# Two-layer sequence model with retention, RWKV, feed-forward and attention branches

A Trainium2 kernel in Tile, and a series of changes to it. Each change is traced through the code, then its result is given.

The kernel runs L = 2 rounds of `layer1` (RWKV, retention, `fox_part`, gated feed-forward) and `layer2` (attention kinds A, B, C and D), with the activations kept in `xT`, and ends in a normalised output. Weights stream from HBM through `load_chunk`, which splits each chunk into an F32R high part and low part; `mm3` then multiplies split operands with three accumulating matmuls. TensorE writes PSUM tiles from the pools `psm`, `pss` and `psr`, and VectorE and ScalarE read them back into SBUF tiles that rotate by tag. Tile orders every read and write from the traced accesses and hands a slot on only when all accesses of its earlier tile are done.

## The inputs

The reference program's inputs, by name, type and shape:

~~~text
x: float32 [1, 256, 1024]
mix_norm: float32 [2, 1024]
w_in: float32 [2, 1024, 5892]
ret_gn: float32 [2, 256]
fox_q_norm: float32 [2, 64]
fox_k_norm: float32 [2, 64]
fox_f_bias: float32 [2, 4]
rwkv_mu: float32 [2, 1024]
rwkv_w0: float32 [2, 256]
rwkv_w2: float32 [2, 64, 256]
rwkv_a0: float32 [2, 256]
rwkv_a2: float32 [2, 64, 256]
rwkv_g2: float32 [2, 128, 256]
rwkv_k_k: float32 [2, 256]
rwkv_k_a: float32 [2, 256]
rwkv_r_k: float32 [2, 256]
rwkv_gn: float32 [2, 256]
p_ret: float32 [2, 256, 1024]
p_fox: float32 [2, 256, 1024]
p_rwkv: float32 [2, 256, 1024]
w_out: float32 [2, 1024, 1024]
ffn_norm: float32 [2, 1024]
w_gate_up: float32 [2, 1024, 5632]
w_down: float32 [2, 2816, 1024]
norm_g_2: float32 [2, 1024]
w_in_2: float32 [2, 1024, 3328]
w_out_2: float32 [2, 1024, 1024]
qn_a_2: float32 [2, 64]
kn_a_2: float32 [2, 64]
sink_b_2: float32 [2, 4]
rpb_c_2: float32 [2, 4, 15, 31]
lam_q1_2: float32 [2, 32]
lam_k1_2: float32 [2, 32]
lam_q2_2: float32 [2, 32]
lam_k2_2: float32 [2, 32]
subln_d_2: float32 [2, 64]
final_g_2: float32 [1024]
~~~

## The kernel

This version passes the check below. Parts that the changes do not touch are left out, as marked.

~~~python
import math
from contextlib import ExitStack
import numpy as np
import concourse.bass as bass
import concourse.tile as tile
from concourse import mybir
F32 = mybir.dt.float32
F32R = mybir.dt.float32r
I32 = mybir.dt.int32
AF = mybir.ActivationFunctionType
ALU = mybir.AluOpType
AX = mybir.AxisListType
PSUM = bass.MemoryType.PSUM
P = 128
S = 256
D = 1024
KT = D // P
L = 2
HD = 64
D_FF = 2816
NFF = D_FF // P
CH = 1024
CHMAX = CH
RW_BUFS = {"r10": 7, "r11": 7, "sh": 4, "lth": 1, "lsg": 1, "q2": 8, "q4": 5, "cp": 2, "df": 1, "sel": 1, "xe": 1, "pd": 2, "st": 3}
T2_BUFS = {"t1k": 3, "t2k": 3, "t4k": 3, "s384": 2, "v": 2, "sg": 1}
NEG = -1e30
NORM_EPS = 1e-6
E_HALF = math.exp(-0.5)
RET0, FOX0, RWK0, GAT0 = 0, 1024, 1796, 2820
RW_PERM = np.concatenate([
# ... lines 31 to 33 left out
GQ = np.concatenate([np.arange(h * HD, (h + 1) * HD) for h in (0, 2, 1, 3)])
def _constants():
    p = np.arange(P)
    c = {}
    c["ident"] = np.eye(P)
    c["ones"] = np.ones((P, P))
    c["bones"] = (p[:, None] // 64 == p[None, :] // 64).astype(np.float64)
# ... lines 41 to 58 left out
    def tab(pos, inv):
        ang = (pos.astype(np.float32)[:, None] * inv.astype(np.float32)[None, :]).astype(np.float32)
        return np.cos(ang.astype(np.float64)), np.sin(ang.astype(np.float64))
    def full(parts):
        cs = np.concatenate([np.concatenate([a, a], axis=1) for a, _ in parts], axis=1)
        sn = np.concatenate([np.concatenate([-b, b], axis=1) for _, b in parts], axis=1)
        return [np.concatenate([z[:P], z[P:]], axis=1) for z in (cs, sn)]
    def inv(d):
        return np.power(np.float32(10000.0), -(np.arange(0, d, 2).astype(np.float32) / np.float32(d)))
# ... lines 68 to 72 left out
def _slices(widths):
    out, o = {}, 0
    for n, w in widths:
        out[n] = (o, w)
        o += w
    return out, o
C_W = [("ident", 128), ("ones", 128),
# ... lines 80 to 83 left out
C_SL, C_N = _slices(C_W)
C_CUT = {"main": (0, C_SL["bones"][0]), "one": (C_SL["bones"][0], C_SL["cosax"][0]), "two": (C_SL["mask3"][0], C_N)}
# ... lines 86 to 88 left out
LORA_N = 512
P2_W = [("normg", 8), ("qn", 64), ("kn", 64), ("sink", 4), ("lam", 128), ("subln", 64)]
P2_SL, P2_N = _slices(P2_W)
def stream1_sizes():
    e = [CH] * 8
    e += [CH] * 8
    e += [CH] * 4 + [520] * 4
    e += [CH] * (24 + 6 + 8 + 44)
    e += [CH, 896, 896] * 8
    return e
def stream2_sizes(last):
    e = [CH] * (12 + 8 + 4 + 2)
    return e + ([CH] * 8 if last else [768] * 8 + [CH] * 2)
def build(tc, A, out, tap=None):
    nc = tc.nc
    ctx = ExitStack()
    with ctx:
        _body(tc, nc, ctx, A, out, tap)
def _body(tc, nc, ctx, A, out, tap):
    V, ACT, G, PE = nc.vector, nc.scalar, nc.gpsimd, nc.tensor
    MUL, ADD, SUB, MAX = ALU.mult, ALU.add, ALU.subtract, ALU.max
    main = ctx.enter_context(tc.tile_pool(name="main", bufs=1))
    wraw = ctx.enter_context(tc.tile_pool(name="wraw", bufs=3))
    wsp = ctx.enter_context(tc.tile_pool(name="wsp", bufs=3))
    small = ctx.enter_context(tc.tile_pool(name="small", bufs=4))
    psm = ctx.enter_context(tc.tile_pool(name="psm", bufs=3, space=PSUM))
    pss = ctx.enter_context(tc.tile_pool(name="pss", bufs=3, space=PSUM))
    psr = ctx.enter_context(tc.tile_pool(name="psr", bufs=2, space=PSUM))
    def T(name, ap):
        if tap is not None:
            tap(tc, name, ap)
    p1t = main.tile([P, P1_N], F32, name="p1t", tag="par", bufs=2)
    nc.sync.dma_start(out=p1t, in_=A["p1"][0])
    xT = main.tile([P, KT, S], F32, name="xT")
    cst = {}
    def load_const(n):
        a, b = C_CUT[n]
        t = main.tile([P, b - a], F32, name=f"cst_{n}", tag="cst_main" if n == "main" else "cst")
        nc.sync.dma_start(out=t, in_=A["cst"][:, a:b])
        cst.pop("one", None)
        cst[n] = (t, a, b)
    def C(n):
        o, w = C_SL[n]
        for t, a, b in cst.values():
            if a <= o < b:
                return t[:, o - a:o - a + w]
    def copy(eng, o, i):
        if eng is ACT:
            ACT.copy(out=o, in_=i)
        else:
            eng.tensor_copy(o, i)
    cursor = {"i": 0, "off": 0, "src": None, "sizes": None}
    ahead = []
    def open_stream(src, sizes):
        cursor.update(i=0, off=0, src=src, sizes=sizes)
    def chunk():
        return ahead.pop(0) if ahead else load_chunk()
    def load_chunk(parts=1, between=None):
        e = cursor["sizes"][cursor["i"]]
        o = cursor["off"]
        cursor["i"] += 1
        cursor["off"] += P * e
        raw = wraw.tile([P, CHMAX], F32, name="raw", tag="raw")
        hi = wsp.tile([P, CHMAX], F32R, name="whi", tag="whi", bufs=3)
        lo = wsp.tile([P, CHMAX], F32R, name="wlo", tag="wlo")
        src = cursor["src"][o:o + P * e].rearrange("(p e) -> p e", p=P)
        for i in range(parts):
            sl = slice(i * e // parts, (i + 1) * e // parts)
            nc.sync.dma_start(out=raw[:, sl], in_=src[:, sl])
            ACT.copy(out=hi[:, sl], in_=raw[:, sl])
            V.tensor_sub(lo[:, sl], raw[:, sl], hi[:, sl].bitcast(F32))
            if between is not None and i == 0:
                between()
        return hi[:, :e], lo[:, :e]
    def mm3(ps, a, b, first, last):
        (ah, al), (bh, bl) = a, b
        PE.matmul(ps, lhsT=ah, rhs=bh, start=first, stop=False)
        PE.matmul(ps, lhsT=ah, rhs=bl, start=False, stop=False)
        PE.matmul(ps, lhsT=al, rhs=bh, start=False, stop=last)
    def fm_tile(ps, xop):
        fm_tiles([ps], xop, KT)
    def fm_tiles(pst, xop, cut):
        chs = [[z.rearrange("p (k m) -> p k m", k=KT) for z in chunk()] for _ in pst]
        for ks in (range(cut), range(cut, KT)):
            for ps, ch in zip(pst, chs):
                for k in ks:
                    mm3(ps, (ch[0][:, k], ch[1][:, k]), (xop[0][:, k], xop[1][:, k]), k == 0, k == KT - 1)
    def tm_block(pst, xop, n, kper):
        for c0 in range(0, KT, kper):
            ch = [z.rearrange("p (k m) -> p k m", k=kper) for z in chunk()]
            for kk in range(kper):
                k = c0 + kk
                for tt in range(2):
                    tsl = slice(tt * P, (tt + 1) * P)
                    mm3(pst[tt][:, :n], (xop[0][:, k, tsl], xop[1][:, k, tsl]), (ch[0][:, kk], ch[1][:, kk]),
                        k == 0, k == KT - 1)
    def mmt(name="mm"):
        return psm.tile([P, 512], F32, name=name, tag="mm")
    def smt(name="sm"):
        return pss.tile([P, 512], F32, name=name, tag="sm")
    class Tags:
        def __init__(self, pool, bufs):
            self.pool, self.bufs = pool, bufs
        def tile(self, shape, dt, name, tag):
            return self.pool.tile(shape, dt, name=name, tag=tag, bufs=self.bufs[tag])
    def srt(name="sr"):
        return psr.tile([P, 512], F32, name=name, tag="sr")
    def sm(shape, name, dt=F32):
        return small.tile([P] + list(shape), dt, name=name, tag=f"s_{name}_{int(np.prod(shape))}", bufs=2)
    def rsqrt(src, n, name, scale=1.0, eps=None, floor=None):
        ms = sm([n], name + "ms")
        if floor is not None:
# ... lines 201 to 219 left out
    def new_op(name):
        hi = main.tile([P, KT, S], F32R, name=name + "h", tag="oph")
        lo = main.tile([P, KT, S], F32R, name=name + "l", tag="opl")
        acc = main.tile([P, S], F32, name=name + "acc", tag="acc")
        return hi, lo, acc
    def square(k, acc):
        x = xT[:, k, :]
        if k == 0:
            ACT.activation(out=acc, in_=x, func=AF.Square)
        else:
            sq = small.tile([P, S], F32, name="sq", tag="sq", bufs=2)
            ACT.activation(out=sq, in_=x, func=AF.Square)
            (V if k >= KT - 2 else G).tensor_add(acc, acc, sq)
    def prep(k, gcol, op, sq=True):
        hi, lo, acc = op
        x = xT[:, k, :]
        ACT.activation(out=hi[:, k, :], in_=x, func=AF.Copy, scale=gcol)
        V.scalar_tensor_tensor(out=lo[:, k, :], in0=x, scalar=gcol, in1=hi[:, k, :].bitcast(F32), op0=MUL, op1=SUB)
        if sq and k > 0:
            square(k - 1, acc)
        if sq and k == KT - 1:
            square(k, acc)
    def residual(m, n, ps, gain, op, scale=0.5):
        xs = xT[:, m:m + n, :].rearrange("p a b -> p (a b)")
        V.scalar_tensor_tensor(out=xs, in0=ps, scalar=scale, in1=xs, op0=MUL, op1=ADD)
        for k in range(m, m + n):
            prep(k, gain(k), op)
    def rstd(op):
        acc = op[2]
        ps = smt("psr")
        for tt in range(2):
            PE.matmul(ps[:, tt:tt + 1], lhsT=acc[:, tt * P:(tt + 1) * P], rhs=ones[:, 0:1], start=True, stop=True)
        rc = rsqrt(ps[:, 0:2], 2, "rc", 1.0 / D, NORM_EPS)
        rcol = main.tile([P, 2], F32, name="rcol", tag="rcol", bufs=2)
        V.tensor_copy(rcol, rc)
        return rcol
    def rstd_rows(rcol):
        dg = small.tile([P, 2, P], F32, name="dg", tag="sq", bufs=2)
        for tt in range(2):
            V.tensor_scalar(dg[:, tt, :], ident, rcol[:, tt:tt + 1], None, op0=MUL)
        return dg
    def rstd_bc(dg):
        ps2 = smt("psb")
        PE.matmul(ps2[:, :S], lhsT=ones, rhs=dg.rearrange("p a b -> p (a b)"), start=True, stop=True)
        rbc = main.tile([P, S], F32, name="rbc", tag="rbc", bufs=1)
        ACT.copy(out=rbc, in_=ps2[:, :S])
        return rbc
    def bcast(ap, axis, shape):
        return ap.unsqueeze(axis).to_broadcast(shape)
    def rope(pool, qk, nh, cosn, sinn, nseg, tag):
# ... lines 270 to 272 left out
        a = pool.tile([P, 2, nh, HD], F32, name="ropa", tag=tag)
        b = pool.tile([P, 2, nh, HD], F32, name="ropb", tag=tag)
# ... lines 275 to 282 left out
    def head_sumsq(pool, src, nh, tag):
        sq = pool.tile([P, 2, nh, HD], F32, name="hsq", tag=tag)
        ACT.activation(out=sq, in_=src, func=AF.Square)
        ss = sm([2 * nh], "hss")
        V.reduce_sum(out=ss.rearrange("p (t h) -> p t h", t=2), in_=sq, axis=AX.X)
        return ss
    def silu2(pool, ps, rcol, hrcol, tag, dst, tt):
        gs = pool.tile([P, S], F32, name="gs", tag=tag)
        th = pool.tile([P, S], F32, name="gth", tag=tag)
        ACT.activation(out=gs, in_=ps, func=AF.Copy, scale=rcol[:, tt:tt + 1])
        ACT.activation(out=th, in_=ps, func=AF.Tanh, scale=hrcol[:, tt:tt + 1])
        V.scalar_tensor_tensor(out=dst, in0=th, scalar=1.0, in1=gs, op0=ADD, op1=MUL)
    def to_fm(src):
        ps = smt("pfm")
        v = ps.rearrange("p (f t) -> p f t", f=2)
        for tt in range(2):
            for f in range(2):
                PE.transpose(v[:, f, tt * P:(tt + 1) * P], src[:, tt, f * P:(f + 1) * P], ident)
        return v
    def layernorm(alloc, ps, n, eps):
        y3 = ps.rearrange("p (g d) -> p g d", d=HD)
        shp = [P, n, HD]
        def tmp(name):
            return alloc(name).rearrange("p (g d) -> p g d", d=HD)
# ... lines 307 to 309 left out
        V.tensor_scalar(mu, s1, 1.0 / HD, None, op0=MUL)
        yc, sq, yn = tmp("yc"), tmp("ysq"), tmp("yn")
        V.tensor_tensor(yc, y3, bcast(mu, 2, shp), op=SUB)
        ACT.activation(out=sq, in_=yc, func=AF.Square)
        s2 = sm([n], "s2")
        V.reduce_sum(out=s2, in_=sq, axis=AX.X)
        r = rsqrt(s2, n, "ln", 1.0 / HD, eps)
        V.tensor_tensor(yn, yc, bcast(r, 2, shp), op=MUL)
        return yn
    def layer1(l, op, pp, nxt):
        def PR(n):
            o, w = P1_SL[n]
            return pp[:, o:o + w]
        if l:
            open_stream(A[f"w1_{l}"], stream1_sizes())
        hop = (op[0], op[1])
        lctx = ExitStack()
        with lctx:
            mx = lctx.enter_context(tc.tile_pool(name=f"mx{l}", bufs=1))
            tctx = ExitStack()
            rw = Tags(tctx.enter_context(tc.tile_pool(name=f"rw{l}", bufs=2)), RW_BUFS)
            t2 = Tags(tctx.enter_context(tc.tile_pool(name=f"t2{l}", bufs=2)), T2_BUFS)
            def new_y():
                return [mx.tile([P, 2, S], F32R, name=f"y{z}", tag=f"y{z}", bufs=2) for z in "hl"]
            gt = [mx.tile([P, KT, S], F32, name="gt", tag="gt", bufs=2) for b in range(2)]
            yw = [mx.tile([P, 2, S], F32R, name=f"yw{z}") for z in "hl"]
            rcol, hrcol, rbc = rwkv_part(l, PR, op, mx, rw, yw)
            y0 = new_y()
            ret_part(PR, hop, rcol, hrcol, t2, y0)
            y1 = new_y()
            fox_part(PR, hop, rcol, t2, y1)
            tctx.close()
            mc = lctx.enter_context(tc.tile_pool(name=f"mc{l}", bufs=1))
            mop = [mc.tile([P, KT, S], F32R, name=f"mop{z}") for z in "hl"]
            def gates(dst):
                for m2 in range(4):
                    ps = mmt()
                    for j in range(2):
                        fm_tile(ps[:, j * S:(j + 1) * S], hop)
                    gz = dst[:, 2 * m2:2 * m2 + 2, :]
                    V.tensor_tensor(gz, ps.rearrange("p (j t) -> p j t", j=2), bcast(rbc, 1, [P, 2, S]), op=MUL)
                    ACT.activation(out=gz, in_=gz, func=AF.Tanh, scale=0.5)
# ... lines 352 to 377 left out
            gt.append(mx.tile([P, KT, S], F32, name="gt", tag="gt", bufs=2))
# ... lines 379 to 396 left out
        with tc.tile_pool(name=f"ff{l}", bufs=1) as ff, tc.tile_pool(name=f"ft{l}", bufs=3) as ft:
            ah = ff.tile([P, NFF, S], F32R, name="ah")
            al = ff.tile([P, NFF, S], F32R, name="al")
            rbc2 = None
            def act(i, pst):
                gu = ft.tile([P, 2, S], F32, name="gu")
# ... lines 403 to 407 left out
                th = ft.tile([P, S], F32, name="fth")
                ACT.activation(out=th, in_=gu[:, 0], func=AF.Tanh, scale=0.5)
                sg = ft.tile([P, S], F32, name="fsg")
                V.scalar_tensor_tensor(out=sg, in0=th, scalar=1.0, in1=gu[:, 0], op0=ADD, op1=MUL)
                af = ft.tile([P, S], F32, name="faf")
# ... lines 413 to 443 left out
    def ret_part(PR, hop, rcol, hrcol, t2, yop):
        ps = [mmt(), mmt()]
        tm_block(ps, hop, 512, 2)
        qk = t2.tile([P, 2, 8, HD], F32, name="rqk", tag="t4k")
# ... lines 448 to 451 left out
        v = t2.tile([P, 2, S], F32, name="rv", tag="v")
        sg = t2.tile([P, 2, S], F32, name="rsg", tag="sg")
# ... lines 454 to 458 left out
        qT = t2.tile([P, 2, 2, S], F32, name="rqT", tag="t4k")
# ... lines 460 to 463 left out
        for h in range(4):
# ... lines 465 to 468 left out
            sT = t2.tile([P, 384], F32, name="rsT", tag="s384")
# ... lines 470 to 476 left out
        yn = layernorm(lambda n: t2.tile([P, 512], F32, name=n, tag="t2k"), po, 8, 1e-5)
        y = t2.tile([P, 2, S], F32, name="ry", tag="t2k")
# ... lines 479 to 488 left out
    def fox_part(PR, hop, rcol, t2, yop):
        ps = [mmt(), mmt()]
        tm_block(ps, hop, 512, 2)
        qk = t2.tile([P, 2, 8, HD], F32, name="fqk", tag="t4k")
# ... lines 493 to 496 left out
        v = t2.tile([P, 2, S], F32, name="fv", tag="v")
# ... lines 498 to 520 left out
        aug = t2.tile([P, 2, 8, 66], F32, name="aug", tag="t4k")
# ... lines 522 to 529 left out
        qT = t2.tile([P, 2, 2, S], F32, name="fqT", tag="t4k")
        kT = t2.tile([P, 2, 2, S], F32, name="fkT", tag="t4k")
        for z, dst in ((0, qT), (1, kT)):
            for h2 in range(2):
                pt = smt("fpt")
                for j in range(2):
                    for tt in range(2):
                        PE.transpose(pt[0:66, j * S + tt * P:j * S + (tt + 1) * P], aug[:, tt, 4 * z + 2 * h2 + j, :], ident)
                dd = dst[0:66, h2].rearrange("p a b -> p (a b)")
                if z:
                    ACT.activation(out=dd, in_=pt[0:66], func=AF.Copy, scale=gc[0:66])
                else:
                    V.tensor_copy(dd, pt[0:66])
        sums = sm([2, 4], "fsum")
        po = smt("fpo")
        fm = C("mask3")
        for h in range(4):
            pT = t2.tile([P, 3, P], F32, name="fpT", tag="s384")
            pp = smt("fpp")
            for tt in range(2):
                nj = (tt + 1) * P
                sc = smt("fsc")
                PE.matmul(sc[:, :nj], lhsT=qT[0:66, h // 2, h % 2, tt * P:(tt + 1) * P], rhs=kT[0:66, h // 2, h % 2, 0:nj],
                          start=True, stop=True)
                lm = t2.tile([P, S], F32, name="flm", tag="t1k")
                mxv = sm([1], "fmx")
                V.tensor_tensor_reduce(out=lm[:, :nj], in0=sc[:, :nj], in1=fm[:, 384 - nj:], scale=1.0, scalar=-3e38,
                                       op0=ADD, op1=MAX, accum_out=mxv)
                nm = sm([1], "fnm")
                V.tensor_scalar(nm, mxv, -1.0, None, op0=MUL)
                pe = t2.tile([P, S], F32, name="fpe", tag="t1k")
                ACT.activation(out=pe[:, :nj], in_=lm[:, :nj], func=AF.Exp, bias=nm, accum_out=sums[:, tt, h:h + 1])
                for jt in range(tt + 1):
                    PE.transpose(pp[:, (tt + jt) * P:(tt + jt + 1) * P], pe[:, jt * P:(jt + 1) * P], ident)
            copy(ACT if h % 2 else V, pT.rearrange("p a b -> p (a b)"), pp[:, 0:384])
            vh = slice(h * HD, (h + 1) * HD)
            PE.matmul(po[:, h * HD:(h + 1) * HD], lhsT=pT[:, 0], rhs=v[:, 0, vh], start=True, stop=True)
            PE.matmul(po[:, S + h * HD:S + (h + 1) * HD], lhsT=pT[:, 1], rhs=v[:, 0, vh], start=True, stop=False)
            PE.matmul(po[:, S + h * HD:S + (h + 1) * HD], lhsT=pT[:, 2], rhs=v[:, 1, vh], start=False, stop=True)
        rs = sm([8], "frs")
        V.reciprocal(rs, sums.rearrange("p a b -> p (a b)"))
        y = t2.tile([P, 2, S], F32, name="fy", tag="t2k")
        V.tensor_tensor(y.rearrange("p t (h d) -> p (t h) d", h=4), po.rearrange("p (g d) -> p g d", d=HD),
                        bcast(rs, 2, [P, 8, HD]), op=MUL)
        pt = to_fm(y)
        ACT.copy(out=yop[0], in_=pt)
        V.tensor_sub(yop[1], pt, yop[0].bitcast(F32))
        T("yfox_h", yop[0])
        T("yfox_l", yop[1])
    def rwkv_part(l, PR, op, mx, rw, yop):
        hop = (op[0], op[1])
        def q2t(name, g=4):
            return rw.tile([P, 512], F32, name=name, tag="q2").rearrange("p (g t) -> p g t", g=g)
        def q4t(name, w=1024):
            return rw.tile([P, w], F32, name=name, tag="q4")
        lora = mx.tile([P, LORA_N], F32, name="lora")
        nc.sync.dma_start(out=lora, in_=A["lora"][l])
        wa2, g2 = lora[:, 0:256], lora[:, 256:512]
        par = sm([8], "par")
# ... lines 589 to 594 left out
        def c4(t):
            return t.rearrange("p (c t) -> p c t", c=4)
        sh, arv, pst = {}, {}, []
        th = sg = rbc = None
        def shift(m):
            nonlocal th, sg
            cp = rw.tile([P, S + 1], F32, name="cp", tag="cp")
            G.memset(cp[:, 0:1], 0.0)
            V.tensor_mul(cp[:, 1:S + 1], pst[m], rbc)
            df = rw.tile([P, S], F32, name="df", tag="df")
# ... lines 605 to 610 left out
            else:
                sh[m] = rw.tile([P, S], F32, name="sh", tag="sh")
                V.scalar_tensor_tensor(out=sh[m], in0=df, scalar=mc, in1=cp[:, 1:S + 1], op0=MUL, op1=ADD)
            if m == 1:
                th, sg = [rw.tile([P, S], F32, name=n, tag=n) for n in ("lth", "lsg")]
# ... lines 616 to 623 left out
        hrcol = main.tile([P, 2], F32, name="hrcol", tag="hrcol", bufs=2)
# ... lines 625 to 640 left out
    def rwkv_head_pair(z, PR, par, kS, rS, arv, th, sg, wa2, g2, yop, q2t, q4t, rw, hs, rm, c4):
        def r1t(name, w=S):
            return rw.tile([P, w], F32, name=name, tag=f"r1{z}")
# ... lines 644 to 702 left out
        def GM(c, e):
            return gm[:, 4 * e + c, :]
        def pair(t, c, e):
            return t[hs[e], c, e:e + 2, :].rearrange("p s d -> p (s d)")
# ... lines 707 to 733 left out
        sel = rw.tile([P, 4, 16], F32, name="sel", tag="sel")
        V.reduce_sum(out=sel, in_=dd.rearrange("p g (i t) -> p g t i", i=4), axis=AX.X)
        ae = q4t("ae", 1088).rearrange("p (g t u) -> p g t u", g=4, u=17)
        xe = rw.tile([P, 4, 17], F32, name="xe", tag="xe")
# ... lines 738 to 742 left out
        for t in range(1, 16):
            pd = rw.tile([P, 4, 17], F32, name="pd", tag="pd")
# ... lines 745 to 756 left out
        def flat(t):
            return t.rearrange("p g t -> p (g t)")
# ... lines 759 to 766 left out
        Y = X
        for it in range(3):
# ... lines 769 to 773 left out
            Y = Yn
        W = r1t("W").rearrange("p (g d) -> p g d", d=HD)
# ... lines 776 to 782 left out
        QT = r1t("QT").rearrange("p (g d) -> p g d", d=HD)
        MS = r1t("MS").rearrange("p (g d) -> p g d", d=HD)
# ... lines 785 to 793 left out
        for c in range(3):
# ... lines 795 to 800 left out
            sn = rw.tile([P, 64], F32, name="st", tag="st")
# ... lines 802 to 812 left out
        for e in range(2):
            ACT.copy(out=yrv[:, :, e], in_=pys[e][:, 0:P].rearrange("p (t d) -> p t d", t=2))
        yn = layernorm(r1t, yr, 4, 64e-5)
        pt3 = srt("pyT")
        for tt in range(2):
            PE.transpose(pt3[:, tt * P:(tt + 1) * P], yn[:, 2 * tt:2 * tt + 2, :].rearrange("p e d -> p (e d)"), ident)
        y = r1t("wy")
        V.scalar_tensor_tensor(out=y, in0=pt3[:, 0:S], scalar=PR("rgn")[:, zc], in1=bon, op0=MUL, op1=ADD)
        V.tensor_mul(y, y, gF)
        ACT.copy(out=yop[0][:, z], in_=y)
        V.tensor_sub(yop[1][:, z], y, yop[0][:, z].bitcast(F32))
    def layer2(l, op, pp, nxt, last):
        def PR(n):
            o, w = P2_SL[n]
            return pp[:, o:o + w]
        open_stream(A[f"w2_{l}"], stream2_sizes(last))
        hop = (op[0], op[1])
        hrcol = main.tile([P, 2], F32, name="hrcol", tag="hrcol", bufs=2)
        rcol = None
        lam_init = 0.8 - 0.6 * math.exp(-0.3 * l)
        lctx = ExitStack()
        with lctx:
            mp = lctx.enter_context(tc.tile_pool(name=f"mp{l}", bufs=1))
            b3 = lctx.enter_context(tc.tile_pool(name=f"b3{l}", bufs=1))
            b2 = lctx.enter_context(tc.tile_pool(name=f"b2{l}", bufs=4))
            rpb = mp.tile([P, 4, 2, S], F32, name="rpb")
            nc.sync.dma_start(out=rpb, in_=A["rpb"][l])
            mixh = mp.tile([P, KT, S], F32R, name="mixh")
            mixl = mp.tile([P, KT, S], F32R, name="mixl")
            def b3t(name, w):
                if w == 768:
                    return b3.tile([P, 768], F32, name=name, tag="rope", bufs=5)
                return b3.tile([P, 512], F32, name=name, tag="head", bufs=10)
            def b2t(name):
                return b2.tile([P, 512], F32, name=name, tag="b2")
# ... lines 848 to 854 left out
            nlam = main.tile([P, 1], F32, name="nlam", tag="nlam", bufs=2)
            V.tensor_sub(nlam, le[:, 1:2], le[:, 0:1])
            V.tensor_scalar(nlam, nlam, -lam_init, None, op0=ADD)
            def qkv(kind):
# ... lines 859 to 866 left out
                qk = mp.tile([P, 1024], F32, name="qk", tag="qk", bufs=2)[:, 0:2 * nh * HD].rearrange("p (t h d) -> p t h d", t=2, h=nh)
                v = mp.tile([P, 512], F32, name="v", tag="v", bufs=3).rearrange("p (t w) -> p t w", t=2)
# ... lines 869 to 874 left out
            def gates(ps, go, kind):
                sg = mp.tile([P, 2, S], F32, name=f"sg{kind}")
                for tt in range(2):
                    silu2(b2, ps[tt][:, go:go + S], rcol, hrcol, "b2h", sg[:, tt], tt)
                if kind == "D":
                    sgf = sg.rearrange("p t (h d) -> p (t h) d", d=HD)
                    G.tensor_tensor(sgf, sgf, bcast(PR("subln"), 1, [P, 8, HD]), op=MUL)
                return sg
            def turn(kind, qk):
                nk = 4 if kind == "C" else 2
                nh = 4 + nk
# ... lines 886 to 897 left out
                if kind != "C":
                    cn, sn, ns = {"A": ("cosax", "sinax", 2), "B": ("cos64", "sin64", 1), "D": ("cos32", "sin32", 2)}[kind]
                    a = b3t("ra", 2 * nh * HD).rearrange("p (t h d) -> p t h d", t=2, h=nh)
                    b = b3t("rb", 2 * nh * HD).rearrange("p (t h d) -> p t h d", t=2, h=nh)
                    hd = HD // ns // 2
                    cs = C(cn).rearrange("p (t d) -> p t d", t=2)
                    s5 = C(sn).rearrange("p (t n u d) -> p t n u d", t=2, n=ns, u=2)
                    V.tensor_tensor(a, qk, bcast(cs, 2, [P, 2, nh, HD]), op=MUL)
                    for tt in range(2):
                        q5 = qk[:, tt].rearrange("p h (n u d) -> p h n u d", n=ns, u=2)
                        b5 = b[:, tt].rearrange("p h (n u d) -> p h n u d", n=ns, u=2)
                        for n in range(ns):
                            G.tensor_tensor(b5[:, :, n], q5[:, :, n, ::-1, :], bcast(s5[:, tt, n], 1, [P, nh, 2, hd]), op=MUL)
                    V.tensor_add(a, a, b)
                    qk = a
                return qk
            def attend(kind, qk, v):
                nk = 4 if kind == "C" else 2
                nh = 4 + nk
                npair = nh // 2
                ksc = 32.0 ** -0.5 if kind == "D" else 0.125
                qT = b2.tile([P, 2, S], F32, name="qT2", tag="qT2", bufs=2)
                kT = b2.tile([P, 2, S], F32, name="kT2", tag="kT2", bufs=2)
                qkf = qk.rearrange("p t h d -> p t (h d)")
                for z, dst in ((0, qT), (1, kT)):
                    nf = 2 if z == 0 else npair - 2
                    pt = smt("pqk")
                    for f in range(nf):
                        for tt in range(2):
                            PE.transpose(pt[:, f * S + tt * P:f * S + (tt + 1) * P],
                                         qkf[:, tt, (2 * z + f) * P:(2 * z + f + 1) * P], ident)
                    dd = dst[:, 0:nf].rearrange("p a b -> p (a b)")
                    if z:
                        ACT.activation(out=dd, in_=pt[:, 0:nf * S], func=AF.Copy, scale=ksc)
                    else:
                        V.tensor_copy(dd, pt[:, 0:nf * S])
                sums = sm([2, 4], "sums")
                po = srt("po2")
                bm = [C("mask3")[:, 128:384], C("mask3")[:, 0:256]]
                s0 = sm([2, 4], "s0")
                s1 = sm([2, 4], "s1")
                sden = sm([2, 4], "sden")
                pws, pTs = {}, {}
                def scores(h):
                    pr, e = h // 2, h % 2
                    kp = pr if kind == "C" else 0
                    pw = pws[h] = b3t("pw", 512).rearrange("p (t j) -> p t j", t=2)
                    if kind == "D":
                        ee = []
                        for c in range(2):
                            rows = slice(e * 64 + c * 32, e * 64 + c * 32 + 32)
                            sc = smt("sc2").rearrange("p (t j) -> p t j", t=2)
                            for tt in range(2):
                                PE.matmul(sc[:, tt], lhsT=qT[rows, pr, tt * P:(tt + 1) * P], rhs=kT[rows, kp, :],
                                          start=True, stop=True)
                            mxv = sm([2], "dmx")
                            V.reduce_max(out=mxv, in_=sc, axis=AX.X)
                            nm = sm([2], "dnm")
                            V.tensor_scalar(nm, mxv, -1.0, None, op0=MUL)
                            ex = b3t("ex", 512).rearrange("p (t j) -> p t j", t=2)
                            for tt in range(2):
                                ACT.activation(out=ex[:, tt], in_=sc[:, tt], func=AF.Exp, bias=nm[:, tt:tt + 1],
                                               accum_out=(s0, s1)[c][:, tt, h:h + 1])
                            ee.append(ex)
                        cf = sm([2], "cf")
                        V.reciprocal(cf, s1[:, :, h])
                        V.tensor_mul(cf, cf, s0[:, :, h])
                        V.tensor_scalar(cf, cf, nlam, None, op0=MUL)
                        for tt in range(2):
                            V.scalar_tensor_tensor(out=pw[:, tt], in0=ee[1][:, tt], scalar=cf[:, tt:tt + 1], in1=ee[0][:, tt],
                                                   op0=MUL, op1=ADD)
                        return
                    rows = slice(e * 64, e * 64 + 64)
                    sc = smt("sc2").rearrange("p (t j) -> p t j", t=2)
                    for tt in range(2):
                        PE.matmul(sc[:, tt], lhsT=qT[rows, pr, tt * P:(tt + 1) * P], rhs=kT[rows, kp, :],
                                  start=True, stop=True)
                    mxv = sm([2], "mxv")
                    nm = sm([2], "nmv")
                    if kind == "A":
                        V.reduce_max(out=mxv, in_=sc, axis=AX.X)
                        src = sc
                    else:
                        src = b3t("lm", 512).rearrange("p (t j) -> p t j", t=2)
                        for tt in range(2):
                            init = PR("sink")[:, h:h + 1] if kind == "B" else -3e38
                            msk = bm[tt] if kind == "B" else rpb[:, h, tt]
                            V.tensor_tensor_reduce(out=src[:, tt], in0=sc[:, tt], in1=msk, scale=1.0, scalar=init,
                                                   op0=ADD, op1=MAX, accum_out=mxv[:, tt:tt + 1])
                    V.tensor_scalar(nm, mxv, -1.0, None, op0=MUL)
                    for tt in range(2):
                        ACT.activation(out=pw[:, tt], in_=src[:, tt], func=AF.Exp, bias=nm[:, tt:tt + 1],
                                       accum_out=sums[:, tt, h:h + 1])
                    if kind == "B":
                        es = sm([2], "es")
                        ACT.activation(out=es, in_=nm, func=AF.Exp, bias=PR("sink")[:, h:h + 1])
                        V.tensor_add(sden[:, :, h], sums[:, :, h], es)
                def flip(h):
                    pp2 = smt("pp2").rearrange("p (j i) -> p j i", j=2)
                    for jt in range(2):
                        for tt in range(2):
                            PE.transpose(pp2[:, jt, tt * P:(tt + 1) * P], pws[h][:, tt, jt * P:(jt + 1) * P], ident)
                    pTs[h] = b3t("pT", 512).rearrange("p (j i) -> p j i", j=2)
                    copy(ACT if h % 2 else V, pTs[h], pp2)
                def weigh(h):
                    vc = slice(h * HD, (h + 1) * HD) if kind == "C" else slice((h % 2) * HD, (h % 2 + 1) * HD)
                    for tt in range(2):
                        for jt in range(2):
                            PE.matmul(po[:, tt * S + h * HD:tt * S + (h + 1) * HD], lhsT=pTs[h][:, jt, tt * P:(tt + 1) * P],
                                      rhs=v[:, jt, vc], start=(jt == 0), stop=(jt == 1))
# ... lines 1008 to 1018 left out
                o1 = mp.tile([P, 512], F32, name=f"o1{kind}")
# ... lines 1020 to 1028 left out
                return o1
            def finish(kind, mi, o1, sg):
                fs = 0.5 * (1.0 - lam_init) if kind == "D" else 0.5
                V.tensor_mul(o1, o1, sg.rearrange("p t w -> p (t w)"))
                T(f"o{kind}{l}", o1)
                pt = to_fm(o1.rearrange("p (t w) -> p t w", t=2))
                mh, ml = mixh[:, mi:mi + 2], mixl[:, mi:mi + 2]
                ACT.activation(out=mh, in_=pt, func=AF.Copy, scale=fs)
                V.scalar_tensor_tensor(out=ml.rearrange("p a b -> p (a b)"), in0=pt.rearrange("p a b -> p (a b)"), scalar=fs,
                                       in1=mh.rearrange("p a b -> p (a b)").bitcast(F32), op0=MUL, op1=SUB)
# ... lines 1039 to 1064 left out
            if not last:
                def add_x(m2, ps):
                    xs = xT[:, 2 * m2:2 * m2 + 2, :].rearrange("p a b -> p (a b)")
                    V.tensor_add(xs, ps, xs)
# ... lines 1069 to 1078 left out
                for c in range(2):
                    ch = [z.rearrange("p (m k n) -> p m k n", m=4, k=2) for z in chunk()]
                    for m2 in range(2):
                        ps = mmt()
                        for j in range(2):
                            for k in range(2):
                                mm3(ps[:, j * S:(j + 1) * S], (ch[0][:, 2 * m2 + j, k], ch[1][:, 2 * m2 + j, k]),
                                    (mixh[:, order[6 + k]], mixl[:, order[6 + k]]), k == 0, k == 1)
                        m4 = 2 * c + m2
# ... lines 1088 to 1090 left out
                T(f"xb{l}", xT)
                return nop
            pm = [mmt(), mmt(), mmt(), srt()]
            fx = mp.tile([P, 2, D], F32, name="fx")
            for tt in range(2):
                for c in range(2):
                    pt = smt("pxr")
                    for k in range(4):
                        PE.transpose(pt[:, k * P:(k + 1) * P], xT[:, 4 * c + k, tt * P:(tt + 1) * P], ident)
                    copy(ACT if c else V, fx[:, tt, c * 512:(c + 1) * 512], pt)
            fg = mp.tile([P, D], F32, name="fg")
            nc.sync.dma_start(out=fg, in_=A["fg"])
            ss = sm([2, 2], "fss")
            chs = [None] * KT
            def piece(n, tt, c):
                k = order[n]
                tsl = slice(tt * P, (tt + 1) * P)
                csl = slice(c * 512, (c + 1) * 512)
                mm3(pm[2 * tt + c], (mixh[:, k, tsl], mixl[:, k, tsl]), (chs[n][0][:, csl], chs[n][1][:, csl]),
                    n == 0, n == KT - 1)
            warm2 = small.tile([P, 1], F32, name="warm2", tag="warm", bufs=1)
# ... lines 1112 to 1114 left out
                    for tt in range(2):
                        for c in range(2):
                            piece(n, tt, c)
            tc.keep_in_program_order(ACT.activation(out=warm2, in_=rcol[:, 0:1], func=AF.Sqrt))
            for tt in range(2):
                gx = []
                for c in range(2):
                    csl = slice(c * 512, (c + 1) * 512)
                    for n in range(KT - 3, KT):
                        piece(n, tt, c)
                    V.tensor_add(fx[:, tt, csl], pm[2 * tt + c], fx[:, tt, csl])
                    sq = b2t("fsq")
                    ACT.activation(out=sq, in_=fx[:, tt, csl], func=AF.Square, accum_out=ss[:, tt, c:c + 1])
                    gx.append(b2t("gx"))
                    G.tensor_mul(gx[c], fx[:, tt, csl], fg[:, csl])
                r = sm([1], "finr")
                V.tensor_add(r, ss[:, tt, 0:1], ss[:, tt, 1:2])
                r1 = sm([1], "finm")
                V.tensor_scalar(r1, r, 1.0 / D, NORM_EPS, op0=MUL, op1=ADD)
                r2 = sm([1], "fins")
                ACT.activation(out=r2, in_=r1, func=AF.Sqrt)
                r3 = sm([1], "fini")
                V.reciprocal(r3, r2)
                for c in range(2):
                    csl = slice(c * 512, (c + 1) * 512)
                    if c:
                        V.tensor_scalar(fx[:, tt, csl], gx[c], r3, None, op0=MUL)
                    else:
                        ACT.activation(out=fx[:, tt, csl], in_=gx[c], func=AF.Copy, scale=r3)
                    (nc.scalar if c else nc.sync).dma_start(out=out[tt * P:(tt + 1) * P, csl], in_=fx[:, tt, csl])
    op = new_op("op0")
    mg = P1_SL["mixg"][0]
    open_stream(A["w1_0"], stream1_sizes())
    warm = small.tile([P, 1], F32, name="warm", tag="warm", bufs=1)
    G.memset(warm, 0.0)
    ACT.activation(out=warm, in_=warm, func=AF.Tanh)
    def load_x(k):
        nc.sync.dma_start(out=xT[:, k:k + 2, :], in_=A["xT"][:, k:k + 2, :])
        for j in range(k, k + 2):
            prep(j, p1t[:, mg + j:mg + j + 1], op, False)
# ... lines 1155 to 1162 left out
    load_const("main")
    ident, ones = C("ident"), C("ones")
    load_const("one")
    p1b = main.tile([P, P1_N], F32, name="p1t", tag="par", bufs=2)
    nc.sync.dma_start(out=p1b, in_=A["p1"][1])
    op = layer1(0, op, p1t, lambda k: p1b[:, mg + k:mg + k + 1])
    q1 = main.tile([P, P2_N], F32, name="q1", tag="p2", bufs=2)
    nc.sync.dma_start(out=q1, in_=A["p2"][0])
    q2 = main.tile([P, P2_N], F32, name="q2", tag="p2", bufs=2)
# ... lines 1172 to 1177 left out
def _fm(w):
    k, m = w.shape
    return w.reshape(k // P, P, m // P, P).transpose(2, 1, 0, 3)
def _tm(w, kper):
    k, n = w.shape
    return w.reshape(k // P // kper, kper, P, n).transpose(0, 2, 1, 3)
def _pack(parts):
    return np.concatenate([np.ascontiguousarray(x).reshape(-1) for x in parts])
def _cols(v, n):
    return np.ascontiguousarray(v.reshape(n, P).T)
def _rep(v):
    return np.broadcast_to(v.reshape(1, -1), (P, v.size))
def host_arrays(I):
    g = {k: np.asarray(v) for k, v in I.items()}
    H = {}
# ... lines 1193 to 1259 left out
def kernel(**inputs):
    import concourse.bacc as _bacc
    from concourse.bass_utils import run_bass_kernel_spmd as _run
    H = host_arrays(inputs)
    nc = _bacc.Bacc("TRN2", target_bir_lowering=False, num_devices=1)
    aps = {k: nc.dram_tensor(f"in_{k}", v.shape, F32, kind="ExternalInput").ap() for k, v in H.items()}
    out = nc.dram_tensor("out_0", (S, D), F32, kind="ExternalOutput").ap()
    with tile.TileContext(nc) as tc:
        build(tc, aps, out)
    r = _run(nc, [{f"in_{k}": v for k, v in H.items()}], core_ids=[0])
    return np.asarray(r.results[0]["out_0"]).reshape(1, S, D)
~~~

## The check

Each version is built for the chip and then run in the instruction-level simulator with its race detector on. The run must end, and the outputs must be finite and agree with the reference within bounds. A version can fail by a data race (a PSUM bank conflict among them), a semaphore race, a deadlock, NaN or inf, wrong values, a read of memory that it has not written, or a refusal by the build. The simulator fills memory that was never written with NaN and refuses most reads of bytes that still belong to an earlier tile. Tile gives a tile its slot at its first write; tiles of one tag take their slots in the order in which the code first writes them, while other ready work may be reordered; a deadlock over slots is found when the kernel is built.

## Change 1, to the kernel above

~~~diff
--- before.py
+++ after.py
@@ -24,6 +24,8 @@
 RW_BUFS = {"r10": 7, "r11": 7, "sh": 4, "lth": 1, "lsg": 1, "q2": 8, "q4": 5, "cp": 2, "df": 1, "sel": 1, "xe": 1, "pd": 2, "st": 3}
 T2_BUFS = {"t1k": 3, "t2k": 3, "t4k": 3, "s384": 2, "v": 2, "sg": 1}
 NEG = -1e30
+POOL1 = ()
+POOL2 = ()
 NORM_EPS = 1e-6
 E_HALF = math.exp(-0.5)
 RET0, FOX0, RWK0, GAT0 = 0, 1024, 1796, 2820
@@ -139,8 +141,8 @@
             eng.tensor_copy(o, i)
     cursor = {"i": 0, "off": 0, "src": None, "sizes": None}
     ahead = []
-    def open_stream(src, sizes):
-        cursor.update(i=0, off=0, src=src, sizes=sizes)
+    def open_stream(src, sizes, pool=()):
+        cursor.update(i=0, off=0, src=src, sizes=sizes, pool=pool)
     def chunk():
         return ahead.pop(0) if ahead else load_chunk()
     def load_chunk(parts=1, between=None):
@@ -825,7 +827,7 @@
         def PR(n):
             o, w = P2_SL[n]
             return pp[:, o:o + w]
-        open_stream(A[f"w2_{l}"], stream2_sizes(last))
+        open_stream(A[f"w2_{l}"], stream2_sizes(last), POOL2)
         hop = (op[0], op[1])
         hrcol = main.tile([P, 2], F32, name="hrcol", tag="hrcol", bufs=2)
         rcol = None
@@ -916,8 +918,7 @@
                 nh = 4 + nk
                 npair = nh // 2
                 ksc = 32.0 ** -0.5 if kind == "D" else 0.125
-                qT = b2.tile([P, 2, S], F32, name="qT2", tag="qT2", bufs=2)
-                kT = b2.tile([P, 2, S], F32, name="kT2", tag="kT2", bufs=2)
+                qT, kT = [[b2.tile([P, 2, S], F32R, name=f"{n}{z}", tag=f"{n}{z}", bufs=2) for z in "hl"] for n in ("qT", "kT")]
                 qkf = qk.rearrange("p t h d -> p t (h d)")
                 for z, dst in ((0, qT), (1, kT)):
                     nf = 2 if z == 0 else npair - 2
@@ -926,11 +927,10 @@
                         for tt in range(2):
                             PE.transpose(pt[:, f * S + tt * P:f * S + (tt + 1) * P],
                                          qkf[:, tt, (2 * z + f) * P:(2 * z + f + 1) * P], ident)
-                    dd = dst[:, 0:nf].rearrange("p a b -> p (a b)")
-                    if z:
-                        ACT.activation(out=dd, in_=pt[:, 0:nf * S], func=AF.Copy, scale=ksc)
-                    else:
-                        V.tensor_copy(dd, pt[:, 0:nf * S])
+                    dh, dl = [w[:, 0:nf].rearrange("p a b -> p (a b)") for w in dst]
+                    src, sc = pt[:, 0:nf * S], ksc if z else 1.0
+                    ACT.activation(out=dh, in_=src, func=AF.Copy, scale=sc)
+                    V.scalar_tensor_tensor(out=dl, in0=src, scalar=sc, in1=dh.bitcast(F32), op0=MUL, op1=SUB)
                 sums = sm([2, 4], "sums")
                 po = srt("po2")
                 bm = [C("mask3")[:, 128:384], C("mask3")[:, 0:256]]
@@ -948,8 +948,7 @@
                             rows = slice(e * 64 + c * 32, e * 64 + c * 32 + 32)
                             sc = smt("sc2").rearrange("p (t j) -> p t j", t=2)
                             for tt in range(2):
-                                PE.matmul(sc[:, tt], lhsT=qT[rows, pr, tt * P:(tt + 1) * P], rhs=kT[rows, kp, :],
-                                          start=True, stop=True)
+                                mm3(sc[:, tt], [w[rows, pr, tt * P:(tt + 1) * P] for w in qT], [w[rows, kp, :] for w in kT], True, True)
                             mxv = sm([2], "dmx")
                             V.reduce_max(out=mxv, in_=sc, axis=AX.X)
                             nm = sm([2], "dnm")
@@ -970,8 +969,7 @@
                     rows = slice(e * 64, e * 64 + 64)
                     sc = smt("sc2").rearrange("p (t j) -> p t j", t=2)
                     for tt in range(2):
-                        PE.matmul(sc[:, tt], lhsT=qT[rows, pr, tt * P:(tt + 1) * P], rhs=kT[rows, kp, :],
-                                  start=True, stop=True)
+                        mm3(sc[:, tt], [w[rows, pr, tt * P:(tt + 1) * P] for w in qT], [w[rows, kp, :] for w in kT], True, True)
                     mxv = sm([2], "mxv")
                     nm = sm([2], "nmv")
                     if kind == "A":
@@ -1091,13 +1089,13 @@
                 T(f"xb{l}", xT)
                 return nop
             pm = [mmt(), mmt(), mmt(), srt()]
-            fx = mp.tile([P, 2, D], F32, name="fx")
+            fx = [mp.tile([P, D], F32, name="fx", tag="qk", bufs=2) for _ in range(2)]
             for tt in range(2):
                 for c in range(2):
                     pt = smt("pxr")
                     for k in range(4):
                         PE.transpose(pt[:, k * P:(k + 1) * P], xT[:, 4 * c + k, tt * P:(tt + 1) * P], ident)
-                    copy(ACT if c else V, fx[:, tt, c * 512:(c + 1) * 512], pt)
+                    copy(ACT if c else V, fx[tt][:, c * 512:(c + 1) * 512], pt)
             fg = mp.tile([P, D], F32, name="fg")
             nc.sync.dma_start(out=fg, in_=A["fg"])
             ss = sm([2, 2], "fss")
@@ -1122,11 +1120,11 @@
                     csl = slice(c * 512, (c + 1) * 512)
                     for n in range(KT - 3, KT):
                         piece(n, tt, c)
-                    V.tensor_add(fx[:, tt, csl], pm[2 * tt + c], fx[:, tt, csl])
+                    V.tensor_add(fx[tt][:, csl], pm[2 * tt + c], fx[tt][:, csl])
                     sq = b2t("fsq")
-                    ACT.activation(out=sq, in_=fx[:, tt, csl], func=AF.Square, accum_out=ss[:, tt, c:c + 1])
+                    ACT.activation(out=sq, in_=fx[tt][:, csl], func=AF.Square, accum_out=ss[:, tt, c:c + 1])
                     gx.append(b2t("gx"))
-                    G.tensor_mul(gx[c], fx[:, tt, csl], fg[:, csl])
+                    G.tensor_mul(gx[c], fx[tt][:, csl], fg[:, csl])
                 r = sm([1], "finr")
                 V.tensor_add(r, ss[:, tt, 0:1], ss[:, tt, 1:2])
                 r1 = sm([1], "finm")
@@ -1138,13 +1136,13 @@
                 for c in range(2):
                     csl = slice(c * 512, (c + 1) * 512)
                     if c:
-                        V.tensor_scalar(fx[:, tt, csl], gx[c], r3, None, op0=MUL)
+                        V.tensor_scalar(fx[tt][:, csl], gx[c], r3, None, op0=MUL)
                     else:
-                        ACT.activation(out=fx[:, tt, csl], in_=gx[c], func=AF.Copy, scale=r3)
-                    (nc.scalar if c else nc.sync).dma_start(out=out[tt * P:(tt + 1) * P, csl], in_=fx[:, tt, csl])
+                        ACT.activation(out=fx[tt][:, csl], in_=gx[c], func=AF.Copy, scale=r3)
+                    (nc.scalar if c else nc.sync).dma_start(out=out[tt * P:(tt + 1) * P, csl], in_=fx[tt][:, csl])
     op = new_op("op0")
     mg = P1_SL["mixg"][0]
-    open_stream(A["w1_0"], stream1_sizes())
+    open_stream(A["w1_0"], stream1_sizes(), POOL1)
     warm = small.tile([P, 1], F32, name="warm", tag="warm", bufs=1)
     G.memset(warm, 0.0)
     ACT.activation(out=warm, in_=warm, func=AF.Tanh)
~~~

The change splits `qT` and `kT` into F32R high and low tiles multiplied through `mm3`, replaces the single `fx` tile with two tiles under tag `qk`, and adds empty `POOL1` and `POOL2` arguments. Two things are to be checked: whether both `fx` tiles get `qk` slots whose earlier readers have finished, and whether the added `b2` tiles fit in SBUF.

Each `fx` tile is `[P, D]` F32, 4 KiB per partition, the size of the `[P, 1024]` `qk` tiles, and the tag has `bufs=2`. A tile takes its slot at its first write, here `copy(ACT if c else V, fx[tt][:, c * 512:(c + 1) * 512], pt)`. The printed readers of `qk` are the products into `ra` and `rb` in `turn` and the transposes of `qkf` into `pqk` in `attend`. None of these waits for an `fx`, and Tile frees a slot only after all its accesses. The first copy into each `fx` therefore waits for finished readers, and two tiles fill two slots.

In `b2`, two tags of 2 KiB times two buffers took 8 KiB; four tags take 16 KiB. In the last layer `mp` gives up the old `fx`, 2 x 1024 x 4 bytes = 8 KiB, so the sum stands. The other layer reaches `return nop` before `fx` and `fg`, 12 KiB that the last layer carried.

`mm3` closes the group of `sc[:, 0]` before `sc[:, 1]` starts. The Trainium skill (PSUM) says a start clears written-bits and leaves the data, so the first half survives.

Verdict: it passes the check.

Result: the version passed the check.

## Change 2, on top of change 1

~~~diff
--- before.py
+++ after.py
@@ -22,7 +22,7 @@
 CH = 1024
 CHMAX = CH
 RW_BUFS = {"r10": 7, "r11": 7, "sh": 4, "lth": 1, "lsg": 1, "q2": 8, "q4": 5, "cp": 2, "df": 1, "sel": 1, "xe": 1, "pd": 2, "st": 3}
-T2_BUFS = {"t1k": 3, "t2k": 3, "t4k": 3, "s384": 2, "v": 2, "sg": 1}
+T2_BUFS = {"t1k": 2, "t2k": 3, "t4k": 3, "s384": 3, "v": 2, "sg": 1}
 NEG = -1e30
 POOL1 = ()
 POOL2 = ()
@@ -158,7 +158,7 @@
             sl = slice(i * e // parts, (i + 1) * e // parts)
             nc.sync.dma_start(out=raw[:, sl], in_=src[:, sl])
             ACT.copy(out=hi[:, sl], in_=raw[:, sl])
-            V.tensor_sub(lo[:, sl], raw[:, sl], hi[:, sl].bitcast(F32))
+            (G if cursor["i"] in cursor["pool"] else V).tensor_sub(lo[:, sl], raw[:, sl], hi[:, sl].bitcast(F32))
             if between is not None and i == 0:
                 between()
         return hi[:, :e], lo[:, :e]
@@ -323,7 +323,7 @@
             o, w = P1_SL[n]
             return pp[:, o:o + w]
         if l:
-            open_stream(A[f"w1_{l}"], stream1_sizes())
+            open_stream(A[f"w1_{l}"], stream1_sizes(), POOL1)
         hop = (op[0], op[1])
         lctx = ExitStack()
         with lctx:
@@ -545,29 +545,41 @@
         sums = sm([2, 4], "fsum")
         po = smt("fpo")
         fm = C("mask3")
-        for h in range(4):
-            pT = t2.tile([P, 3, P], F32, name="fpT", tag="s384")
+        pes, pTs = {}, {}
+        def scores(h):
+            sc = smt("fsc")
+            pe = pes[h] = t2.tile([P, 384], F32, name="fpe", tag="s384")
+            mxv = sm([2], "fmx")
+            sl = (slice(0, P), slice(P, 384))
+            for tt in range(2):
+                PE.matmul(sc[:, sl[tt]], lhsT=qT[0:66, h // 2, h % 2, tt * P:(tt + 1) * P], rhs=kT[0:66, h // 2, h % 2, 0:(tt + 1) * P],
+                          start=True, stop=True)
+                V.tensor_tensor_reduce(out=pe[:, sl[tt]], in0=sc[:, sl[tt]], in1=fm[:, 256 - tt * P:], scale=1.0, scalar=-3e38,
+                                       op0=ADD, op1=MAX, accum_out=mxv[:, tt:tt + 1])
+            nm = sm([2], "fnm")
+            V.tensor_scalar(nm, mxv, -1.0, None, op0=MUL)
+            for tt in range(2):
+                ACT.activation(out=pe[:, sl[tt]], in_=pe[:, sl[tt]], func=AF.Exp, bias=nm[:, tt:tt + 1],
+                               accum_out=sums[:, tt, h:h + 1])
+        def flip(h):
             pp = smt("fpp")
-            for tt in range(2):
-                nj = (tt + 1) * P
-                sc = smt("fsc")
-                PE.matmul(sc[:, :nj], lhsT=qT[0:66, h // 2, h % 2, tt * P:(tt + 1) * P], rhs=kT[0:66, h // 2, h % 2, 0:nj],
-                          start=True, stop=True)
-                lm = t2.tile([P, S], F32, name="flm", tag="t1k")
-                mxv = sm([1], "fmx")
-                V.tensor_tensor_reduce(out=lm[:, :nj], in0=sc[:, :nj], in1=fm[:, 384 - nj:], scale=1.0, scalar=-3e38,
-                                       op0=ADD, op1=MAX, accum_out=mxv)
-                nm = sm([1], "fnm")
-                V.tensor_scalar(nm, mxv, -1.0, None, op0=MUL)
-                pe = t2.tile([P, S], F32, name="fpe", tag="t1k")
-                ACT.activation(out=pe[:, :nj], in_=lm[:, :nj], func=AF.Exp, bias=nm, accum_out=sums[:, tt, h:h + 1])
-                for jt in range(tt + 1):
-                    PE.transpose(pp[:, (tt + jt) * P:(tt + jt + 1) * P], pe[:, jt * P:(jt + 1) * P], ident)
-            copy(ACT if h % 2 else V, pT.rearrange("p a b -> p (a b)"), pp[:, 0:384])
+            for j in range(3):
+                PE.transpose(pp[:, j * P:(j + 1) * P], pes[h][:, j * P:(j + 1) * P], ident)
+            pTs[h] = t2.tile([P, 3, P], F32, name="fpT", tag="s384")
+            copy(ACT if h % 2 else V, pTs[h].rearrange("p a b -> p (a b)"), pp[:, 0:384])
+        def weigh(h):
+            pT = pTs[h]
             vh = slice(h * HD, (h + 1) * HD)
             PE.matmul(po[:, h * HD:(h + 1) * HD], lhsT=pT[:, 0], rhs=v[:, 0, vh], start=True, stop=True)
             PE.matmul(po[:, S + h * HD:S + (h + 1) * HD], lhsT=pT[:, 1], rhs=v[:, 0, vh], start=True, stop=False)
             PE.matmul(po[:, S + h * HD:S + (h + 1) * HD], lhsT=pT[:, 2], rhs=v[:, 1, vh], start=False, stop=True)
+        for n in range(6):
+            if n < 4:
+                scores(n)
+            if 1 <= n < 5:
+                flip(n - 1)
+            if n >= 2:
+                weigh(n - 2)
         rs = sm([8], "frs")
         V.reciprocal(rs, sums.rearrange("p a b -> p (a b)"))
         y = t2.tile([P, 2, S], F32, name="fy", tag="t2k")
@@ -976,7 +988,7 @@
                         V.reduce_max(out=mxv, in_=sc, axis=AX.X)
                         src = sc
                     else:
-                        src = b3t("lm", 512).rearrange("p (t j) -> p t j", t=2)
+                        src = pw
                         for tt in range(2):
                             init = PR("sink")[:, h:h + 1] if kind == "B" else -3e38
                             msk = bm[tt] if kind == "B" else rpb[:, h, tt]
~~~

The change pipelines `fox_part` into `scores`, `flip` and `weigh`, resizes `t1k` and `s384`, lets `src` be `pw` in `attend`, and adds a pool-selected engine for `lo`. Two things are to be checked: whether three `s384` slots serve `fpe` and `fpT` in first-write order without a circular wait, and whether the packed `pe` columns match the mask slices and `pT` blocks.

The loop `for n in range(6)` first writes the `s384` tiles in the order fpe0, fpe1, fpT0, fpe2, fpT1, fpe3, fpT2, fpT3. The transposes in `flip(0)` release fpe0, so fpe2 finds a slot beside fpe1 and fpT0. The copy to fpT1 follows the transposes that release fpe1. `weigh(0)` comes before `scores(3)` and releases fpT0, leaving fpe2 and fpT1 beside fpe3. fpT2 follows the release of fpe2, and fpT3 that of fpe3. Never more than three are live, and every release stands earlier in the code than the write that needs it.

`sl` puts row half 0 in columns 0:128 and half 1 in 128:384. `fm[:, 256 - tt * P:]` gives mask columns 256:384 and 128:384, widths 128 and 256, the same as `fm[:, 384 - nj:]`. Blocks 0, 1 and 2 of `pes[h]` are thus (0,0), (1,0) and (1,1), which `weigh` pairs with `v[:, 0]`, `v[:, 0]` and `v[:, 1]`.

In `attend`, for kinds B and C, `Exp` replaces each `pw[:, tt]` from itself, element by element. `POOL1` and `POOL2` are empty, so V writes every `lo`.

Verdict: it passes the check.

Result: the version passed the check.

## Change 3, on top of change 1

This one passes the check and is taken as given; a later change starts from it.

~~~diff
--- before.py
+++ after.py
@@ -158,7 +158,7 @@
             sl = slice(i * e // parts, (i + 1) * e // parts)
             nc.sync.dma_start(out=raw[:, sl], in_=src[:, sl])
             ACT.copy(out=hi[:, sl], in_=raw[:, sl])
-            V.tensor_sub(lo[:, sl], raw[:, sl], hi[:, sl].bitcast(F32))
+            (G if cursor["i"] in cursor["pool"] else V).tensor_sub(lo[:, sl], raw[:, sl], hi[:, sl].bitcast(F32))
             if between is not None and i == 0:
                 between()
         return hi[:, :e], lo[:, :e]
@@ -323,7 +323,7 @@
             o, w = P1_SL[n]
             return pp[:, o:o + w]
         if l:
-            open_stream(A[f"w1_{l}"], stream1_sizes())
+            open_stream(A[f"w1_{l}"], stream1_sizes(), POOL1)
         hop = (op[0], op[1])
         lctx = ExitStack()
         with lctx:
~~~

## Change 4, on top of change 2

~~~diff
--- before.py
+++ after.py
@@ -22,7 +22,7 @@
 CH = 1024
 CHMAX = CH
 RW_BUFS = {"r10": 7, "r11": 7, "sh": 4, "lth": 1, "lsg": 1, "q2": 8, "q4": 5, "cp": 2, "df": 1, "sel": 1, "xe": 1, "pd": 2, "st": 3}
-T2_BUFS = {"t1k": 2, "t2k": 3, "t4k": 3, "s384": 3, "v": 2, "sg": 1}
+T2_BUFS = {"t1k": 3, "t2k": 3, "t4k": 3, "s384": 2, "v": 2, "sg": 1}
 NEG = -1e30
 POOL1 = ()
 POOL2 = ()
~~~

The change sets `t1k` back to three buffers and `s384` back to two, while `fox_part` keeps its pipelined `scores`, `flip` and `weigh`. Two things are to be checked: whether two `s384` slots let `fpe` and `fpT` be first written in code order without a circular wait, and whether the `pss` slots for `fsc`, `fpp` and `fpo` let the releasing transposes and matmuls proceed.

The `s384` order is fpe0, fpe1, fpT0, fpe2, fpT1, fpe3, fpT2, fpT3, now over two slots. fpT0 takes fpe0's slot after the transposes of `flip(0)`. fpe2 then waits for fpe1, whose last readers are the transposes of `flip(1)`. These stand after `scores(2)` in the code, but they are ready work on another tag and of the `s384` tiles they read only fpe1. fpT1 takes fpT0's slot after `weigh(0)`. fpe3 and fpT2 take those freed by `weigh(1)` and by `flip(2)`; fpT3 takes one freed by `weigh(2)` or `flip(3)`.

Tag `sm` has three slots, in the order fsc0, fsc1, fpp0, fsc2, fpp1, fpo, fsc3, fpp2, fpp3. fsc2 needs only fsc0's slot, free after the reductions into fpe0, so it goes ahead without fpe2. fpp1 takes fsc1's slot and fpo takes fpp0's after the copy to fpT0. That lets `flip(1)` and `weigh(0)` run while fpe2 or fpT1 waits. fsc3 and fpp2 follow fsc2 and fpp1, and fpp3 follows fsc3. No wait leads back to itself.

The two tags shrink from 6.5 KiB to 6 KiB per partition.

Verdict: it passes the check.

Result: the version passed the check.

## Change 5, on top of change 2

~~~diff
--- before.py
+++ after.py
@@ -988,7 +988,7 @@
                         V.reduce_max(out=mxv, in_=sc, axis=AX.X)
                         src = sc
                     else:
-                        src = pw
+                        src = b3t("lm", 512).rearrange("p (t j) -> p t j", t=2)
                         for tt in range(2):
                             init = PR("sink")[:, h:h + 1] if kind == "B" else -3e38
                             msk = bm[tt] if kind == "B" else rpb[:, h, tt]
~~~

The change makes `src` in `attend` a separate `lm` tile from `b3t` for the masked scores, where it had been `pw` itself. Two things are to be checked: whether the ten `head` slots hold `lm`, `pw` and `pT` in first-write order without a circular wait, and whether the `Exp` reads all of its `lm` slice and fills `pw` before `flip` reads it.

For kinds B and C a head first writes `lm` in `V.tensor_tensor_reduce`, then `pw` in `Exp`, then `pT` in `flip`. That is three tiles a head, twelve an `attend`, against ten `head` slots of 2 KiB. An `lm` is released by its own head's two `Exp` calls, and of the `head` tiles these need only that `lm` and the `pw` that follows it in the order. When a `pw` asks for a slot, its own `lm` and at most seven other `pw` and `pT` tiles of its `attend` are held, eight of ten; every earlier `lm` drains because its `pw` already has a slot. A `pT` meets at most seven. A kind's `pw` and `pT` tiles are freed by its own transposes and matmuls, which need no tile of a later kind. No circle forms.

`lm[:, tt]` is 256 columns, written whole from `sc[:, tt]` and a 256-wide `msk`. `nm` depends on both reductions through `mxv`. The two `Exp` calls read `src[:, 0]` and `src[:, 1]` and fill both halves of `pw`, 512 columns. The transposes of `flip` read `pws[h]`, so Tile's read-after-write edge holds each until the half that it reads stands.

Verdict: it passes the check.

Result: the version passed the check.

## Change 6, on top of change 3

~~~diff
--- before.py
+++ after.py
@@ -976,7 +976,7 @@
                         V.reduce_max(out=mxv, in_=sc, axis=AX.X)
                         src = sc
                     else:
-                        src = b3t("lm", 512).rearrange("p (t j) -> p t j", t=2)
+                        src = pw
                         for tt in range(2):
                             init = PR("sink")[:, h:h + 1] if kind == "B" else -3e38
                             msk = bm[tt] if kind == "B" else rpb[:, h, tt]
~~~

The change writes the masked scores of `attend` into `pw` instead of a separate `lm` tile, so that the `Exp` runs in place. Two things are to be checked: whether the in-place `Exp` reads the masked scores of each `pw[:, tt]` before replacing them, and whether the `head` slots still rotate without a circular wait when `pw` is first written by `tensor_tensor_reduce`.

For kinds B and C `V.tensor_tensor_reduce` writes all 256 columns of `pw[:, tt]` and the maximum, started from `init`, into `mxv[:, tt:tt + 1]`. `V.tensor_scalar(nm, mxv, -1.0, None, op0=MUL)` reads both maxima. `Exp` then reads `src[:, tt]` and writes `pw[:, tt]`, the same bytes in the same order, so each masked score is consumed by the element that replaces it. Tile's edges put `Exp` after the reduction and `nm`, and each transpose of `flip` after the `Exp` that writes its half; `sums` comes from the same pass through `accum_out`. Kind A keeps `src = sc`, and kind D returns earlier.

Each B or C head now draws `pw` and `pT` from tag `head`, two tiles. Four heads make eight against ten slots, so one `attend` can hold all its tiles at once. The `pw` and `pT` tiles of an earlier kind are released by that kind's own transposes into `pp2` and matmuls into `po`. Its `pp2` tiles come before the next kind's `sc2` in the order of tag `sm`, so they never wait for the next kind. The reduction always gets its slot.

Verdict: it passes the check.

Result: the version passed the check.

## Change 7, to the kernel above

~~~diff
--- before.py
+++ after.py
@@ -1115,7 +1115,7 @@
                     for tt in range(2):
                         for c in range(2):
                             piece(n, tt, c)
-            tc.keep_in_program_order(ACT.activation(out=warm2, in_=rcol[:, 0:1], func=AF.Sqrt))
+            ACT.activation(out=warm2, in_=ss[:, 0, 0:1], func=AF.Sqrt)
             for tt in range(2):
                 gx = []
                 for c in range(2):
~~~

The change makes the `warm2` Sqrt activation read `ss[:, 0, 0:1]` instead of `rcol[:, 0:1]` and drops the `tc.keep_in_program_order` call around it. Two things are to be checked: whether `ss[:, 0, 0:1]` has been written before `warm2` reads it, and whether the outputs are the same wherever the scheduler places this activation.

`ss = sm([2, 2], "fss")` only names a tile; `sm` writes nothing. The printed writer of `ss[:, 0, 0:1]` is `ACT.activation(out=sq, in_=fx[:, tt, csl], func=AF.Square, accum_out=ss[:, tt, c:c + 1])` at `tt` = 0, `c` = 0. That line stands inside the `for tt in range(2)` loop below the changed line. The `warm2` activation is traced first, so it has no earlier write to wait for. Tile records the pair as write-after-read: the `Square` must wait until `warm2` has read. The read therefore meets bytes of `ss` that were never written.

Dropping `tc.keep_in_program_order` lets the scheduler move the activation, but the write-after-read edge keeps it ahead of the `Square` at every placement, so no order repairs the read. The printed output chain goes from `ss` through `r`, `r1`, `r2` and `r3` to `fx`; `warm2` is not among its inputs. Stale bytes would reach only `warm2`, which no printed line reads. The simulator refuses the uninitialised read of `ss`.

Verdict: it reads memory that it has not written, or goes out of bounds.

Result: the version read memory that it had not written, or went out of bounds.

~~~text
RuntimeError: Attempt to read data for sbuf tensor fss_13667 (id: 2313) accessed memory that's uninitialized
~~~
